# A change to a kernel

A Trainium2 kernel in raw Bass. Each change is traced through the code before it is run; then its result is given, and at the end why.

## The inputs

From the reference program:

~~~python
D_MODEL = 2048
BATCH = 1
SEQ = 256
DEPTH = 1
CHUNK = 64
Q_BLOCK = 128
SB_HEADS = 8
SB_HEAD_DIM = 128
D_SB = SB_HEADS * SB_HEAD_DIM
D_CONV = D_MODEL // 2
CONV_WIDTH = 31
D_FF = 4 * D_MODEL
EPS = 1e-6
IN_SPLITS = (D_SB, D_SB, D_SB, D_CONV, D_CONV, D_MODEL, D_MODEL)
D_IN = sum(IN_SPLITS)
MEM_LEN = 256
RMS_EPS = 1e-6
DN_HEAD_DIM = 128
DN_WIDTH = D_MODEL // 2
DN_HEADS = DN_WIDTH // DN_HEAD_DIM
DN_CONV = 4
DN_CHUNK = 64
RW_HEAD_DIM = 64
RW_WIDTH = D_MODEL - DN_WIDTH
RW_HEADS = RW_WIDTH // RW_HEAD_DIM
RW_DECAY_LORA = 64
RW_AAA_LORA = 64
RW_GATE_LORA = 128
RW_GN_EPS = 64e-5
DN_COLS = 4 * DN_WIDTH + 2 * DN_HEADS
RW_COLS = 3 * RW_WIDTH + RW_DECAY_LORA + RW_AAA_LORA + RW_GATE_LORA
IN_COLS = DN_COLS + RW_COLS
XA_HEADS = 4
XA_HEAD_DIM = 128
XA_WIDTH = XA_HEADS * XA_HEAD_DIM
FFN_HIDDEN = 4 * D_MODEL
_drawn_inputs = setup_inputs
def setup_inputs(seed=0):
    out = dict(first_inputs(seed))
    for name, value in second_inputs(seed + 1).items():
        if name != "x":
            out[name + "_2"] = value
    return out
def setup_inputs(seed=0):
    import zlib
    import numpy as np
    out = dict(_drawn_inputs(seed))
    spreads = {}
    factors = {'g_conv_ln': 3.865,
     'b_conv_ln': 4.654,
     'g_post_mix': 3.362,
     'g_pre_mlp': 3.772,
     'g_post_mlp': 4.06,
     'mix_norm_w_2': 4.854,
     'dn_norm_w_2': 64.0,
     'rw_w2_2': 64.0,
     'rw_a0_2': 5.393,
     'rw_a2_2': 5.964,
     'rw_k_k_2': 64.0,
     'rw_k_a_2': 8.0,
     'rw_ln_w_2': 175.908,
     'rw_ln_b_2': 200.0,
     'xa_norm_w_2': 42.911,
     'mem_norm_w_2': 43.053,
     'ffn_norm_w_2': 35.328,
     'final_norm_w_2': 21.082}
    for name, (base, spread) in spreads.items():
        noise = np.random.default_rng([zlib.crc32(name.encode()), seed]).standard_normal(out[name].shape)
        drawn = base * np.exp(spread * noise) if base else spread * noise
        out[name] = jnp.asarray(drawn.astype(out[name].dtype))
    for name, factor in factors.items():
        out[name] = (out[name] * factor).astype(out[name].dtype)
    return out
~~~

## The kernel

This version passes the check below. Parts that the changes do not touch are left out, as marked.

~~~python
from contextlib import ExitStack
import numpy as np
import concourse.bass as bass
from concourse import mybir
F32 = mybir.dt.float32
F32R = mybir.dt.float32r
ALU = mybir.AluOpType
ACT = mybir.ActivationFunctionType
AX = mybir.AxisListType
P = 128
T = 256
D = 2048
DT = D // P
EPS = 1e-6
PAD = 4
COLS = T + PAD
# ... lines 17 to 39 left out
LEVELS = 7
HALF = P // 2
# ... lines 42 to 47 left out
    before = (i[:, None] < i[None, :]).astype(np.float32)
# ... lines 49 to 51 left out
    return np.concatenate([np.eye(P, dtype=np.float32), np.ones((P, P), np.float32), later, before, big, incl, head],
                          axis=1)
# ... lines 54 to 60 left out
    out.append(np.concatenate([np.eye(HALF, dtype=np.float32)] * 2, axis=0))
    return np.stack(out, axis=1)
# ... lines 63 to 65 left out
        self.k0, self.x_from, self.bias, self.tiles, self.norm = k0, x_from, bias, tiles, norm
        self.tokens = kind in ("tokens", "tokens add")
        self.last = self.tokens and k0 == (FF_PIECES - 1) * D
# ... lines 69 to 71 left out
        self.b0, self.s0, self.sum0, self.sq0 = plan.blocks, plan.slabs, plan.sums, plan.squares
# ... lines 73 to 88 left out
class Steps:
    def __init__(self, sem, names):
        self.sem, self.names, self.n = sem, names, 0
    def at(self, name, r=0):
        return r * len(self.names) + self.names.index(name) + 1
    def done(self, ins, name, r=0):
        self.n += 1
        assert self.at(name, r) == self.n, (name, r, self.names[(self.n - 1) % len(self.names)])
        ins.then_inc(self.sem, 1)
    def wait(self, eng, name, r=0):
        eng.wait_ge(self.sem, self.at(name, r))
# ... lines 100 to 103 left out
def build_program(nc, a, out):
    plan = Plan()
    ctx = ExitStack()
    with ctx:
# ... lines 108 to 115 left out
        def sem(name):
            return ctx.enter_context(nc.semaphore(name))
# ... lines 118 to 130 left out
        work = at("work", [P, 64, COLS], F32)
# ... lines 132 to 141 left out
        def v1(name, i=0):
# ... lines 143 to 181 left out
        att_z, att_zs, att_ln, att_sp, att_s, att_t = [sem("att_" + n) for n in ("z", "zs", "ln", "sp", "s", "t")]
# ... lines 183 to 185 left out
        ln_sum, ln_mid, ln_sq, ln_var, ln_std = [sem("ln_" + n) for n in ("sum", "mid", "sq", "var", "std")]
# ... lines 187 to 195 left out
        def dve_link(ins):
            seq["dve"] += 1
            ins.then_inc(dve_seq, 1)
            nc.vector.wait_ge(dve_seq, seq["dve"])
# ... lines 200 to 203 left out
        def run_blocks(eng, n, unroll, body, after=None, each=None):
# ... lines 205 to 260 left out
        def take_half(act, g, i, v):
# ... lines 262 to 269 left out
            else:
                for t in range(2):
                    c = g.bias + 2 * (i * g.unroll + v) + t
                    ins = nc.scalar.activation(half[:, t], pg[:, par, t, T:2 * T], ACT.Identity,
                                               bias=vec[:, bass.ds(c, 1)])
                ins.then_inc(half_out, 1)
        def gemm_act(act, g, after=None, follows=None, each=None, left=0, after_first=False):
# ... lines 277 to 364 left out
        def gemm_dve(dve, g, after=None, follows=None, each=None, left=0, ahead=None):
# ... lines 366 to 377 left out
        def tokens_slab(pe, g, par, j, slot, s):
            first, last = j == 0, j == g.groups - 1
# ... lines 380 to 395 left out
        def gemm_pe(pe, g, after=None, x_tiles=None, of=None, each=None, begun=0):
# ... lines 397 to 451 left out
        def first_act(act, j):
            act.wait_ge(resid_in[j], 16)
            for k in range(4 * j, 4 * j + 4):
                nc.scalar.activation(xb[:, k, 0:T], resid[:, k], ACT.Copy, scale=v1("g_pre_mix", k)).then_inc(first_hi, 1)
# ... lines 456 to 475 left out
        def norm_root(act, n):
# ... lines 477 to 481 left out
            nc.scalar.activation(rs[:, :], rs[:, :], ACT.Exp, scale=-0.5).then_inc(norm_rs, 1)
# ... lines 483 to 500 left out
        def mem_act(act, k):
# ... lines 502 to 504 left out
            nc.scalar.activation(xb[:, k, 0:T], work[:, MEM + k, PAD:COLS], ACT.Copy,
                                 scale=v2("mem_norm_w_2", k)).then_inc(mem_hi, 1)
# ... lines 507 to 511 left out
        def mem_root_act(act):
# ... lines 513 to 515 left out
            nc.scalar.activation(rs_mem, rs_mem, ACT.Exp, scale=-0.5).then_inc(mem_rs, 1)
# ... lines 517 to 558 left out
        def token_std_act(act, g, n):
# ... lines 560 to 564 left out
            nc.scalar.activation(token_std, token_tot, ACT.Sqrt, scale=1.0 / D, bias=EPS).then_inc(token_sd, 1)
# ... lines 566 to 623 left out
        def gained_act(act, n, m, gain, k):
            nc.scalar.activation(xa[:, k, 0:T], resid[:, k], ACT.Copy, scale=gain(k)).then_inc(norm_hi, 1)
# ... lines 626 to 689 left out
        def y_weight_act(act, k, weight):
            y = work[:, YS + k, PAD:COLS]
            nc.scalar.activation(y, y, ACT.Copy, scale=weight(k)).then_inc(y_weighted, 1)
# ... lines 693 to 711 left out
        def y_scale_dve(dve, e, q, n):
            norm_rs_dve(dve, n)
            dve.wait_ge(y_weighted, DT * e + 4 * q + 4)
            root = rs
            nc.vector.tensor_tensor(y4(q), y4(q), root[:, None, :].to_broadcast([P, 4, T]), ALU.mult).then_inc(y_ready, 1)
# ... lines 717 to 727 left out
        def next_act(act, e, n, q, weight):
            if not e:
                wait_added(act, e, q)
            for k in range(4 * q, 4 * q + 4):
                if e:
                    act.wait_ge(acc_tile, k + 1)
                nc.scalar.activation(xa[:, k, 0:T], resid[:, k], ACT.Copy, scale=weight(k)).then_inc(norm_hi, 1)
# ... lines 735 to 810 left out
        def att_act(act, m):
# ... lines 812 to 817 left out
            if m % 2 == 0:
# ... lines 819 to 825 left out
                act_link(nc.scalar.activation(la[:, :], la[:, :], ACT.Exp, scale=-1.0))
                nc.scalar.activation(la[:, :], la[:, :], ACT.Ln, bias=1.0).then_inc(att_ln, 1)
            else:
                act.wait_ge(att_t, h + 1)
                nc.scalar.activation(la[:, :], zs[:, :], ACT.Exp).then_inc(att_a, 1)
        def att_dve(dve, m):
# ... lines 832 to 838 left out
            if m % 2 == 0:
# ... lines 840 to 844 left out
                dve_link(nc.vector.scalar_tensor_tensor(out=la[:, :], in0=zs[:, :], scalar=0.0, in1=la[:, :],
                                                        op0=ALU.max, op1=ALU.add))
                nc.vector.tensor_tensor(diag(la), diag(la), both("before"), ALU.mult).then_inc(att_sp, 1)
            else:
                dve.wait_ge(att_s, h + 1)
                dve_link(nc.vector.tensor_tensor(zs[:, :], zs[:, :], ps[1][:, 0:3 * P], ALU.subtract))
# ... lines 851 to 869 left out
        def ln_act(act, m):
# ... lines 871 to 873 left out
            if m == 2:
                act.wait_ge(ln_var, 1)
                act_link(nc.scalar.activation(rs[:, :], ps[1][:, 0:T], ACT.Ln, scale=1.0 / CV, bias=EPS))
                nc.scalar.activation(rs[:, :], rs[:, :], ACT.Exp, scale=-0.5).then_inc(ln_std, 1)
            if m in (3, 4):
                act.wait_ge(ln_y, 1)
                for c in range(4 * (m - 3), 4 * (m - 2)):
                    ins = nc.scalar.activation(work[:, 16 + c, PAD:COLS], work[:, TY + c, PAD:COLS], ACT.Sigmoid,
                                               scale=v1("g_conv_ln", c), bias=v1("b_conv_ln", c))
# ... lines 883 to 890 left out
        def ln_dve(dve, m):
# ... lines 892 to 895 left out
            if m == 3:
                dve.wait_ge(ln_y, 1)
                for c in range(8):
                    ins = nc.vector.tensor_scalar(work[:, TK + c, PAD:COLS], work[:, TY + c, PAD:COLS],
                                                  v1("g_conv_ln", c), v1("b_conv_ln", c), ALU.mult, ALU.add)
# ... lines 901 to 910 left out
        def pair(x, m, a0=0, a1=T):
            return x[:, 2 * m:2 * m + 2, a0:a1]
        def gate_act(act, t0, m, done):
            nc.scalar.activation(pair(gates(t0), m), pair(gates(t0), m), ACT.Sigmoid).then_inc(done, 1)
        def merge_act(act, m):
            if m >= 0:
                act.wait_ge(merged, m + 1)
                nc.scalar.activation(pair(xa, m), pair(gates(TGS), m), ACT.Copy).then_inc(merged_hi, 1)
        def merge_dve(dve, m):
            if m >= 1:
                dve.wait_ge(merged_hi, m)
                nc.vector.tensor_tensor(pair(xa, m - 1, T, 2 * T), pair(gates(TGS), m - 1),
                                        pair(xa, m - 1).bitcast(F32), ALU.subtract).then_inc(x_ready, 2)
            if m < 8:
                dve.wait_ge(evacuated, g_cvo.b0 + m + 3)
                nc.vector.tensor_tensor(pair(gates(TGS), m), pair(gates(TGS), m), pair(gates(TGC), m),
# ... lines 927 to 935 left out
        DQ, DK, DV, DZ, RR, RK, RV, RL, RG, GA, GB = 0, 8, 16, 24, 32, 40, 48, 56, 57, 58, 59
        g_dn = Gemm(plan, "dn", w2in, D, 0, 1024, xa, "normed", (work, DQ, PAD), norm=4)
        g_gab = Gemm(plan, "gab", w2in, D, 4096, BW, xa, "normed", (work, GA, PAD), tiles=1, norm=4)
        g_vz = Gemm(plan, "dn vz", w2in, D, 1024, 3072, xa, "normed", (work, DK, PAD), norm=4)
# ... lines 940 to 954 left out
        masks = over("masks", [P, LEVELS, HALF], "work", 60 * COLS * 4)
        dnc = over("dnc", [P, 24, T], "xb", 0)
        slot = lambda name, n: over(name, [P, 8, P], "xb", 4096 * n)
        dn_at_, dn_n, dn_e, dn_v = (slot(f"dn_{x}", n) for n, x in ((0, "attn"), (1, "n"), (6, "e"), (7, "v")))
        dn_xx = over("dn_xx", [P, 2, 2, 4, HALF], "xb", 4096 * 2)
        dn_xt = slot("dn_xt", 3)
        dn_nm, dn_tt = (over(f"dn_{x}", [P, 8, HALF], "xb", 4096 * n) for n, x in ((4, "nm"), (5, "tt")))
        dn_eq = over("dn_eq", [P, 4, P], "xb", 4096 * 2)
# ... lines 963 to 996 left out
        rw_xx = [over(f"rw_xx{c}", [P, 2, 2, 4, HALF], "xa", byte) for c, byte in enumerate((8192, 12288, 28672))]
# ... lines 998 to 1004 left out
        rw_g2 = over("rw_g2", [P, 1024], "xa", 20480)
        xs = over("xs", [P, 8, T], "work", 16 * COLS * 4)
# ... lines 1007 to 1015 stand in the diff
        half4 = lambda n: ps[n][:, 0:T].rearrange("p (b c) -> p b c", b=4)
        upper4 = lambda n: ps[2 * n][:, T:2 * T].rearrange("p (b c) -> p b c", b=4)
        update = lambda n: p4[:, 2 * n:2 * n + 2, T:T + P].rearrange("p x (b c) -> p x b c", b=4)
# ... lines 1019 to 1027 left out
        swapped = ((LOW, HIGH), (HIGH, LOW))
        def inverse_pe(pe, S, r, upper, nm, xx, tt):
            last = LEVELS - 1
# ... lines 1031 to 1037 stand in the diff
                        if l == last:
                            ins = nc.tensor.matmul(half4(2 * n)[LOW, m], lhsT=upper[:, 4 * n + m], rhs=xx[LOW, n, 0, m],
                                                   start=True, stop=True)
                            continue
                        for h, o in swapped:
                            if l:
                                ins = nc.tensor.matmul(half4(2 * n)[o, m], lhsT=nm[l % len(nm)][h, 4 * n + m], rhs=xx[h, n, 0, m],
                                                       start=True, stop=True)
                            else:
                                ins = nc.tensor.matmul(half4(2 * n)[h, m], lhsT=nm[0][h, 4 * n + m], rhs=const("ident")[h, h],
                                                       start=True, stop=True)
                    S.pe.done(ins, f"t{l}{s_}", r)
# ... lines 1050 to 1052 left out
                for s_, (n, four) in FOUR.items():
                    S.act.wait(pe, f"t{l}{s_}", r)
                    for m in range(4):
                        if l == last:
                            ins = nc.tensor.matmul(upper4(n)[LOW, m], lhsT=tt[LOW, 4 * n + m], rhs=xx[LOW, n, 1, m],
# ... lines 1058 to 1065 left out
                    S.pe.done(ins, f"u{l}{s_}", r)
                yield
        def inverse_act(act, S, r, xx, tt, xt):
            yield
            for l in range(1, LEVELS):
                h = slice(0, P) if l + 1 < LEVELS else LOW
                for s_, (n, four) in FOUR.items():
                    S.pe.wait(act, f"t{l}{s_}", r)
                    if l > 1:
                        S.pe.wait(act, f"u{l - 1}{s_}", r)
                    S.act.done(nc.scalar.activation(tt[h, four], half4(2 * n)[h], ACT.Copy), f"t{l}{s_}", r)
                if l + 1 == LEVELS:
                    S.dve.wait(act, f"u{l - 1}b", r)
                    for h, o in swapped:
                        ins = nc.scalar.activation(xt[h, :, h].rearrange("p (n m) c -> p n m c", n=2), xx[o, :, 1], ACT.Copy)
                    S.act.done(ins, "xt", r)
                yield
                yield
        mask = lambda l: masks[:, l, None, :].to_broadcast([P, 4, HALF])
        eye = masks[:, LEVELS - 1, None, :].to_broadcast([P, 4, HALF])
        def inverse_m0_dve(S, r, n_, nm):
            for s_, (n, four) in FOUR.items():
                S.dve.done(nc.vector.tensor_tensor(nm[0][:, four], n_[:, four, LOW], mask(0), ALU.mult), f"m0{s_}", r)
        def inverse_x0_dve(dve, S, r, nm, xx):
            S.dve.wait(dve, "m0b", r)
            for h, o in swapped:
                ins = nc.vector.tensor_tensor(xx[o, :, 1], masks[h, LEVELS - 1, None, None, :].to_broadcast([HALF, 2, 4, HALF]),
                                              nm[0][h].rearrange("p (n m) c -> p n m c", n=2), ALU.subtract)
            dve_link(ins)
        def inverse_dve(dve, S, r, n_, nm, xx, xt):
            last = LEVELS - 1
# ... lines 1097 to 1105 stand in the diff
                if not l:
                    continue
                for s_, (n, four) in FOUR.items():
                    S.dve.wait(dve, f"u{l - 1}{s_}", r)
                    S.pe.wait(dve, f"u{l}{s_}", r)
                    if l < last:
                        x = both_alternate(xx, n, l)
                        ins = nc.vector.tensor_tensor(x, x, update(n).rearrange("p x b (q s) -> p x (b q) s", s=1 << l),
                                                      ALU.subtract)
                    else:
# ... lines 1116 to 1121 stand in the diff
                self.pe, self.dve, self.act = (Steps(sem(f"{name}_{e}"), x) for e, x in
                                               (("pe", pe), ("dve", dve), ("act", act)))
        all4 = p4[:, :, :].rearrange("p a (b c) -> p (a b) c", b=2)
        dn_tap, dn_acc, dn_sig, dn_silu = [sem("dn_" + n) for n in ("tap", "acc", "sig", "silu")]
        z_sig, z_done = sem("z_sig"), sem("z_done")
        dn_block = lambda m: g_dn.b0 + m if m < g_dn.blocks else g_vz.b0 + m - g_dn.blocks
        conv_at = lambda m: {10: 22, 11: 18}.get(m, 2 * m)
        def silu_dve(dve, m):
# ... lines 1130 to 1135 stand in the diff
            for j in range(1, 4):
                for c in (2 * m, 2 * m + 1):
                    acc = dnc[:, conv_at(m) + c % 2]
# ... lines 1139 to 1147 left out
        def tap_act(act, m):
            act.wait_ge(evacuated, dn_block(m) + 3)
            if m == 11:
                act.wait_ge(dn_silu, 10)
            for c in (2 * m, 2 * m + 1):
                ins = nc.scalar.activation(dnc[:, conv_at(m) + c % 2], work[:, c, PAD - 3:PAD - 3 + T], ACT.Copy,
                                           scale=v2("dn_conv_w_2", c))
            ins.then_inc(dn_tap, 1)
        def conv_act(act, m):
            act.wait_ge(dn_acc, m + 1)
            pair = slice(2 * m, 2 * m + 2)
            nc.scalar.activation(work[:, pair, PAD:COLS], dnc[:, conv_at(m):conv_at(m) + 2], ACT.Sigmoid).then_inc(dn_sig, 1)
# ... lines 1160 to 1163 left out
                act.wait_ge(z_done, v)
            nc.scalar.activation(shift_d[:, :, :], z_pair(v), ACT.Sigmoid).then_inc(z_sig, 1)
        def z_dve(dve, v):
# ... lines 1167 to 1174 stand in the diff
                z_dve(dve, v - 9)
        def vz_act(act, v):
            if 1 <= v <= 8:
# ... lines 1178 to 1180 left out
            if v < 8:
                tap_act(act, 4 + v)
            if v == 4:
# ... lines 1184 to 1190 stand in the diff
        def l2_square(act, pair):
            act.wait_ge(dn_silu, pair + 5)
            for h in (2 * pair, 2 * pair + 1):
                ins = nc.scalar.activation(l2_sq(h), work[:, DQ + h:DQ + h + 9:8, PAD:COLS], ACT.Square)
            L2.act.done(ins, f"sq{pair % 2}", pair // 2)
        def l2_sum(pe, b):
            L2.act.wait(pe, "sq1", b)
            for n in range(4):
                ins = nc.tensor.matmul(ps[n].rearrange("p (a b) -> p a b", a=2), lhsT=const("ones"), rhs=l2_sq(4 * b + n),
                                       start=True, stop=True)
            L2.pe.done(ins, "sum", b)
# ... lines 1202 to 1219 stand in the diff
            act.wait_ge(masks_in, 32)
            GT.act.done(nc.scalar.activation(gb, ga, ACT.Sigmoid), "beta")
            GT.dve.wait(act, "dt")
            act_link(nc.scalar.activation(s8, ga, ACT.Abs))
            act_link(nc.scalar.activation(s8, s8, ACT.Exp, scale=-1.0))
            GT.act.done(nc.scalar.activation(s8, s8, ACT.Ln, bias=1.0), "ln")
            GT.act.done(nc.scalar.activation(ea[0:2 * DN_H, :], al[:, 0:1], ACT.Exp), "ea")
            yield from skip(9)
            GT.pe.wait(act, "gc")
            GT.act.done(nc.scalar.activation(eg, ps[3][:, 0:16], ACT.Exp), "eg")
# ... lines 1230 to 1236 left out
        def gates_dve(dve):
# ... lines 1238 to 1241 left out
            GT.act.wait(dve, "ln")
# ... lines 1243 to 1252 left out
            GT.act.wait(dve, "eg")
            GT.dve.done(nc.vector.tensor_copy(gc, ps[3][:, 0:16]), "gc")
            GT.dve.wait(dve, "gc")
# ... lines 1256 to 1262 stand in the diff
            GT.dve.wait(pe, "g")
            GT.act.wait(pe, "beta")
            for c in range(2):
                for n, x in enumerate((s8, gb)):
# ... lines 1267 to 1277 left out
            L2.act.wait(pe, "ln", 0)
            l2_sum(pe, 1)
# ... lines 1280 to 1287 stand in the diff
            return work[:, tile, PAD + c * P:PAD + (c + 1) * P]
        def dn_pe(pe, r):
            H = 4 * r
# ... lines 1291 to 1293 left out
            else:
                L2.act.wait(pe, "ln", 1)
            for n, (hh, c) in enumerate(units):
                col = gc[:, 8 * c + H + hh:8 * c + H + hh + 1]
                nc.tensor.transpose(q2(0, n), col.to_broadcast([P, P]), const("ident"))
            for n, (hh, c) in enumerate(units):
                col = gt[:, 16 + 8 * c + H + hh:16 + 8 * c + H + hh + 1]
                ins = nc.tensor.transpose(q2(2, n), col.to_broadcast([P, P]), const("ident"))
# ... lines 1302 to 1308 stand in the diff
                ins = nc.tensor.matmul(q2(0, n), lhsT=k, rhs=k, start=True, stop=True)
# ... lines 1310 to 1315 stand in the diff
            yield
            DN.dve.wait(pe, "n2", r)
            pe.wait_ge(dn_silu, 10 + 2 * r)
            for n, (hh, c) in enumerate(units):
                ins = nc.tensor.transpose(q2(2, n), chunk(DV + H + hh, c), const("ident"))
            DN.pe.done(ins, "v", r)
            DN.dve.wait(pe, "attn", r)
            for hh in range(4):
                ins = nc.tensor.transpose(q2(0, hh), chunk(DK + H + hh, 0), const("ident"))
# ... lines 1325 to 1327 left out
            yield from inverse_pe(pe, DN, r, dn_n[LOW, :, HIGH], [dn_nm], dn_xx, dn_tt)
            DN.act.wait(pe, "xt", r)
            DN.dve.wait(pe, f"u{LEVELS - 1}b", r)
            for hh in range(4):
                ins = nc.tensor.matmul(q2(0, hh), lhsT=dn_xt[:, 2 * hh], rhs=dn_v[:, 2 * hh], start=True, stop=True)
            DN.pe.done(ins, "v0", r)
            yield
            DN.act.wait(pe, "v0", r)
            for hh in range(4):
                ins = nc.tensor.matmul(q2(1, hh), lhsT=dn_k0[:, hh], rhs=dn_v0[:, hh], start=True, stop=True)
            DN.pe.done(ins, "s1", r)
            yield
            DN.act.wait(pe, "s1", r)
            for hh in range(4):
                ins = nc.tensor.matmul(q2(2, hh), lhsT=chunk(DK + H + hh, 1), rhs=dn_s1[:, hh], start=True, stop=True)
# ... lines 1343 to 1345 left out
            for hh in range(4):
                ins = nc.tensor.matmul(q2(3, hh), lhsT=dn_xt[:, 2 * hh + 1], rhs=dn_v[:, 2 * hh + 1], start=True, stop=True)
# ... lines 1348 to 1353 stand in the diff
                nc.tensor.matmul(o(1), lhsT=dn_s1[:, hh], rhs=chunk(DQ + H + hh, 1), start=True, stop=False)
                ins = nc.tensor.matmul(o(1), lhsT=dn_v1[:, hh], rhs=dn_at_[:, 2 * hh + 1], start=False, stop=True)
            DN.pe.done(ins, "o", r)
            yield
        def dn_act(act, r):
            H = 4 * r
            DN.pe.wait(act, "row", r)
            for n, (hh, c) in enumerate(units):
                col = gc[:, 8 * c + H + hh:8 * c + H + hh + 1]
                ins = nc.scalar.activation(dn_e[:, n], quad(0)[:, n], ACT.Relu, scale=-1.0, bias=col)
            DN.act.done(ins, "min", r)
            DN.act.wait(act, "min", r)
            DN.act.done(nc.scalar.activation(dn_e[:, :, :], dn_e[:, :, :], ACT.Exp, scale=-1.0), "e", r)
            DN.act.done(nc.scalar.activation(dn_eq[:, :, :], quad(0)[:, 1:8:2, :], ACT.Exp), "eq", r)
            yield from skip(4 if r else 5)
            DN.pe.wait(act, "v", r)
            for n, (hh, c) in enumerate(units):
                beta = gt[:, 16 + 8 * c + H + hh:16 + 8 * c + H + hh + 1]
                ins = nc.scalar.activation(dn_v[:, n], quad(2)[:, n], ACT.Copy, scale=beta)
            DN.act.done(ins, "v", r)
            DN.pe.wait(act, "k", r)
            for hh in range(4):
                ins = nc.scalar.activation(dn_k0[:, hh], quad(0)[:, hh], ACT.Copy, scale=dn_e[:, 2 * hh, P - 1:P])
            DN.act.done(ins, "k", r)
            yield
            for i, _ in enumerate(inverse_act(act, DN, r, dn_xx, dn_tt, dn_xt)):
# ... lines 1380 to 1382 left out
            four = lambda n: ps[n].rearrange("p (b c) -> p b c", b=4)
            for name, bank, to in (("v0", 0, dn_v0), ("s1", 1, dn_s1), ("v1", 3, dn_v1)):
                DN.pe.wait(act, name, r)
                DN.act.done(nc.scalar.activation(to[:, :, :], four(bank), ACT.Copy), name, r)
                yield
                if name == "s1":
                    yield
            yield
        def dn_dve(dve, r):
            H = 4 * r
            if not r:
                dve_link(nc.vector.memset(dn_xt[HIGH, :, LOW], 0.0))
            yield
            DN.act.wait(dve, "e", r)
            DN.dve.done(nc.vector.tensor_tensor(dn_e[:, :, :], dn_e[:, :, :],
                                                const("incl")[:, None, :].to_broadcast([P, 8, P]), ALU.mult), "mask", r)
            yield from skip(1 if r else 2)
            DN.dve.wait(dve, "mask", r)
            DN.pe.wait(dve, "kk", r)
            DN.dve.done(nc.vector.tensor_tensor(dn_n[:, :, :], quad(0), dn_e[:, :, :], ALU.mult), "n", r)
            DN.dve.wait(dve, "n", r)
            nc.vector.tensor_tensor(dn_n[LOW], dn_n[LOW], quad(2)[LOW], ALU.mult)
            DN.dve.done(nc.vector.tensor_tensor(dn_n[HIGH, :, LOW], dn_n[HIGH, :, HIGH], quad(2)[HIGH, :, HIGH], ALU.mult),
                        "n2", r)
# ... lines 1407 to 1423 stand in the diff
            DN.pe.wait(dve, "m1", r)
            for hh in range(4):
                ins = nc.vector.scalar_tensor_tensor(out=dn_v[:, 2 * hh + 1], in0=quad(2)[:, hh],
                                                     scalar=nbeg[:, 8 + H + hh:8 + H + hh + 1], in1=dn_v[:, 2 * hh + 1],
# ... lines 1428 to 1430 left out
            yield
            DN.pe.wait(dve, "o", r)
# ... lines 1433 to 1438 stand in the diff
            for j in range(8):
                ins = nc.tensor.matmul(all4[:, j], lhsT=const(ones), rhs=src[:, j], start=True, stop=True)
            return ins
        def dnf_pe(pe):
            yield
            DF.act.wait(pe, "sq")
            DF.pe.done(eight("ones", dn_sq), "sum")
            yield
        def dnf_act(act):
# ... lines 1448 to 1450 left out
            DF.pe.wait(act, "sum")
            DF.act.done(nc.scalar.activation(dn_rr[:, :, :], all4, ACT.Ln, scale=1.0 / 128, bias=EPS), "ln")
            DF.act.wait(act, "ln")
            DF.act.done(nc.scalar.activation(dn_rr[:, :, :], dn_rr[:, :, :], ACT.Exp, scale=-0.5), "root")
            yield
        def dnf_dve(dve):
            yield from skip(3)
            DF.act.wait(dve, "root")
# ... lines 1459 to 1479 left out
        def rest_of(gen):
            for _ in gen:
                pass
        rw_r, rw_k, rw_v = (work[:, t:t + 8, PAD:COLS] for t in (RR, RK, RV))
        RP = Trio("rwp", ["wa0", "wa1", "kk", "bonus", "bt", "vt01", "vt23", "b2"],
                  ["scan0", "scan1", "sc", "k", "kk", "ba", "alpha", "beta", "bonus", "kappa", "rho", "bn", "bn3"],
                  ["tanh", "wa0", "wa1", "kkr", "sq", "kf", "max", "ln", "root", "em", "ep", "bonus", "bt", "kt", "vt01",
# ... lines 1487 to 1494 left out
        def shift_dve(dve, g, first, shifted, m):
            dve.wait_ge(evacuated, g.b0 + m + 3)
            t0 = first + 2 * m
            dve_link(nc.vector.tensor_tensor(shift_d[:, :, :], work[:, t0:t0 + 2, PAD - 1:COLS - 1],
# ... lines 1499 to 1510 left out
        def rw_turn_pe(out, x, odd):
            if not odd:
                return nc.tensor.transpose(out, x, const("ident"))
            for p, h in enumerate((LOW, HIGH)):
                ins = nc.tensor.matmul(out[h], lhsT=x[:, (HIGH, LOW)[p]], rhs=const("ident"), start=True, stop=True)
# ... lines 1516 to 1521 left out
        def rwp_pe(pe):
            DF.act.wait(pe, "ln")
            pe.wait_ge(lora_in, 16 * 4)
            RP.act.wait(pe, "tanh")
            for h in range(2):
                if h:
                    RP.act.wait(pe, "wa0")
                for j in range(4):
                    for n, half_ in enumerate((slice(0, 64), slice(64, P))):
# ... lines 1531 to 1545 left out
            for n, src in enumerate((rw_beta, rw_k)):
# ... lines 1547 to 1553 left out
        def rwp_act(act):
            def gates_in(h):
                RP.pe.wait(act, f"wa{h}")
                for j in range(4):
                    i = 4 * h + j
                    nc.scalar.activation(rw_c[:, 2 * i:2 * i + 2, 1:P + 1], all4[:, j].rearrange("p (c t) -> p c t", c=2),
                                         ACT.Sigmoid, bias=v2("rw_w0_2", i))
                    ins = nc.scalar.activation(rw_a[:, i], all4[:, 4 + j], ACT.Sigmoid, bias=v2("rw_a0_2", i))
# ... lines 1562 to 1570 left out
            for j in range(8):
                ins = nc.scalar.activation(rw_kk[:, j], rw_k[:, j], ACT.Copy, scale=v2("rw_k_k_2", j))
# ... lines 1573 to 1578 left out
            for j in range(8):
                ins = nc.scalar.activation(rw_kf[:, j], rw_a[:, j], ACT.Identity, scale=v2("rw_k_a_2", j),
                                           bias=omka[:, j:j + 1])
# ... lines 1582 to 1584 left out
            RP.act.done(nc.scalar.activation(rw_d[:, :, :], all4, ACT.Relu, bias=-1e-24), "max")
            RP.act.wait(act, "max")
            RP.act.done(nc.scalar.activation(rw_d[:, :, :], rw_d[:, :, :], ACT.Ln, bias=1e-24), "ln")
            yield
            RP.act.wait(act, "ln")
            RP.act.done(nc.scalar.activation(rw_d[:, :, :], rw_d[:, :, :], ACT.Exp, scale=-0.5), "root")
            yield
            RP.dve.wait(act, "sc")
            RP.act.done(nc.scalar.activation(rw_em[:, :, :], rw_c[:, :, :], ACT.Exp, scale=RW_DECAY), "em")
            yield
            RP.dve.wait(act, "k")
            RP.act.done(nc.scalar.activation(rw_ep[:, :, :], rw_c[:, :, :], ACT.Exp, scale=-RW_DECAY), "ep")
# ... lines 1597 to 1605 left out
        def rwp_dve(dve):
# ... lines 1607 to 1627 left out
            RP.act.wait(dve, "root")
# ... lines 1629 to 1663 left out
        TOP = LEVELS - 1
# ... lines 1665 to 1669 left out
        RX = Steps(sem("rw_x0"), ["cut", "eye", "x0"])
# ... lines 1671 to 1690 left out
        def rw_inverse_pe(pe, r):
            x = rw_xx[r % 3]
            for l in range(1, TOP):
                for s_, (n, four) in FOUR.items():
# ... lines 1695 to 1697 left out
                    else:
                        RX.wait(pe, "x0", r)
# ... lines 1700 to 1731 left out
        def rw_inverse_dve(dve, r):
            x = rw_xx[r % 3]
            for l in range(1, TOP):
                yield
                for s_, (n, four) in FOUR.items():
# ... lines 1737 to 1739 left out
                    last = l + 1 == TOP
# ... lines 1741 to 1830 left out
        def tail_pe(pe, r):
# ... lines 1832 to 1841 left out
            RT.act.wait(pe, "s1", r)
# ... lines 1843 to 1927 left out
        def tail_act(act, r):
# ... lines 1929 to 1940 left out
            RT.pe.wait(act, "s1", r)
# ... lines 1942 to 1944 left out
            RT.act.wait(act, "s1", r)
# ... lines 1946 to 2044 left out
        def rwn_pe(pe):
# ... lines 2046 to 2051 left out
            RN.act.wait(pe, "ln")
# ... lines 2053 to 2058 left out
        def rwn_act(act):
# ... lines 2060 to 2065 left out
            RN.act.wait(act, "ln")
# ... lines 2067 to 2070 left out
        def rwn_dve(dve):
# ... lines 2072 to 2076 left out
            RN.act.wait(dve, "root")
# ... lines 2078 to 2093 left out
        XA_ = Trio("xat", ["s0", "v", "p0", "p1", "s1", "o0", "o1", "p2", "o2", "p3", "o3"],
                   ["nmax0", "div0", "div1", "p0", "p1", "nmax1", "lo0", "lo1", "div2", "p2", "div3", "p3", "lo2", "lo3"],
                   ["exp0", "exp1", "v", "hi0", "hi1", "exp2", "exp3", "hi2", "hi3"])
        four = lambda q: slice(4 * q, 4 * q + 4)
        two = lambda h: slice(2 * h, 2 * h + 2)
# ... lines 2099 to 2165 left out
        def xat_exp(act, h):
            XA_.dve.wait(act, f"nmax{h // 2}")
            for i in range(2 * h, 2 * h + 2):
                ins = nc.scalar.activation(xs[:, i], all4[:, i], ACT.Exp, scale=XA_D ** -0.5, bias=xm[:, i:i + 1],
# ... lines 2170 to 2192 left out
        def xat_max(dve, q):
            XA_.pe.wait(dve, f"s{q}")
            dve_link(nc.vector.tensor_reduce(xm[:, four(q)], all4[:, four(q)], AX.X, ALU.max))
            XA_.dve.done(nc.vector.tensor_scalar(xm[:, four(q)], xm[:, four(q)], -XA_D ** -0.5, None, ALU.mult), f"nmax{q}")
        def xat_div(dve, h):
            inverse = xm[:, 8 + 2 * h:10 + 2 * h]
            XA_.act.wait(dve, f"exp{h}")
            dve_link(nc.vector.reciprocal(inverse, inverse))
# ... lines 2201 to 2231 left out
        def _(sp):
# ... lines 2233 to 2249 left out
        def _(pool):
# ... lines 2251 to 2259 left out
                    mem_pool(pool, 2 * k + 1)
            norm_pool(pool, 1, mem_pairs)
            for q in (1, 3):
# ... lines 2263 to 2268 stand in the diff
                pool.dma_start(rw_lw[h][64:P, :], a["rw_a2_2"][:, 512 * h:512 * h + 512]).then_inc(lora_in, 16)
            for r in range(4):
                rw_pool(pool, r)
# ... lines 2272 to 2279 left out
        def _(act):
# ... lines 2281 to 2302 left out
            for c in range(8):
                ins = nc.scalar.activation(work[:, TB + c, PAD:COLS], work[:, TB + c, PAD:COLS], ACT.Sigmoid,
                                           bias=v1("b_in", 32 + c))
# ... lines 2306 to 2350 left out
            root = root_later(act, 2, 3)
            for g, n in zip(ff1, ff1[1:] + [g_dn]):
                gemm_act(act, g, token_beside_act(act, g) if g is ff1[-1] else None, follows=n,
                         each=step_of(root) if g is ff1[0] else None, left=2 if n is g_dn else 0, after_first=n is g_dn)
# ... lines 2355 to 2391 left out
            root = ffn_steps()
            for g, n in zip(ff2, ff2[1:] + [None]):
                gemm_act(act, g, token_beside_act(act, g) if g is ff2[-1] else None, follows=n,
                         each=step_of(root) if g is ff2[0] else None)
# ... lines 2396 to 2398 left out
            for h in range(2):
                x = outs[:, 0, 4 * h:4 * h + 4]
                nc.scalar.activation(x, x, ACT.Copy, scale=token_inv[:, 0:1]).then_inc(out_act, 1)
        @block.vector
        def _(dve):
# ... lines 2404 to 2407 left out
            dve_link(nc.vector.memset(work[:, :, 0:PAD], 0.0))
# ... lines 2409 to 2411 left out
            def first_norm():
                yield from fold_steps(dve, 0, 0)
                yield from skip(11)
                for k in range(DT + 2):
# ... lines 2416 to 2419 left out
                    if k < DT:
                        if k >= 2:
                            dve.wait_ge(x_ready, DT + k - 1)
                        nc.vector.scalar_tensor_tensor(out=x_tmp[:, k % 2], in0=resid[:, k], scalar=v1("g_pre_mix", k),
# ... lines 2424 to 2430 left out
            dve_link(nc.vector.memset(u[:, :, 0:UPAD], 0.0))
            dve.wait_ge(glu_sig, 1)
            for c in range(8):
                ins = nc.vector.scalar_tensor_tensor(out=u[:, c, UPAD:UCOLS], in0=work[:, TA + c, PAD:COLS],
                                                     scalar=v1("b_in", 24 + c), in1=work[:, TB + c, PAD:COLS],
                                                     op0=ALU.add, op1=ALU.mult)
            dve_link(ins)
# ... lines 2438 to 2552 left out
        def _(pe):
# ... lines 2554 to 2652 left out
~~~

## The check

Each version is built for the chip and then run in the instruction-level simulator with its race detector on. The run must end, and the outputs must be finite and agree with the reference within bounds. A version can fail by a data race, a semaphore race, a deadlock, NaN or inf, wrong values, a read of memory that it has not written, or a refusal by the build. The simulator fills memory that was never written with NaN and refuses most reads of bytes that still belong to an earlier tile. The race detector takes semaphore waits and drains, with what follows from them, as order. Queue order serves between TensorE's matmuls and transposes, except in the row-tile case below; on another engine it does not order a compute instruction's write after an earlier compute instruction's read, whatever the distance. It also counts as data races, when nothing orders them, two engines on one PSUM bank and 32-partition quadrant, reads included; two matmuls from different row tiles of one tiling mode into one bank and quadrant; and two Pool instructions in which different Q7 cores both read or both write the same 16 partitions, the cores being counted from each operand's start partition. A wait on an engine's compute instruction covers its earlier compute instructions. Most reads of SBUF or PSUM bytes last written under another tensor's name are refused, padding included.

## Change 1, to the kernel above

~~~diff
--- before.py
+++ after.py
@@ -1007,9 +1007,8 @@
         xp = over("xp", [P, 8, T], "work", 16 * COLS * 4 + 8192)
         xv = over("xv", [P, 4, 2, P], "work", 16 * COLS * 4 + 16384)
         inv_pe = [x + s_ for l in range(LEVELS) for x in ([f"t{l}", f"u{l}"] if l else ["t0"]) for s_ in "ab"]
-        inv_dve = ["m0a", "m0b", "m1a", "u0a", "m1b", "u0b"]
-        for l in range(1, LEVELS):
-            inv_dve += ([f"m{l + 1}a", f"m{l + 1}b"] if l + 2 < LEVELS else []) + [f"u{l}a", f"u{l}b"]
+        inv_dve = ["m0a", "m0b"] + [f"u{l}{s_}" for l in range(LEVELS) for s_ in "ab"]
+        inv_pool = [f"m{l}{s_}" for l in range(1, LEVELS - 1) for s_ in "ab"]
         inv_act = [f"t{l}{s_}" for l in range(1, LEVELS) for s_ in "ab"] + ["xt"]
         FOUR = {"a": (0, slice(0, 4)), "b": (1, slice(4, 8))}
         LOW, HIGH = slice(0, HALF), slice(HALF, P)
@@ -1031,7 +1030,7 @@
             for l in range(LEVELS):
                 for s_, (n, four) in FOUR.items():
                     if l < last:
-                        S.dve.wait(pe, f"m{l}{s_}", r)
+                        (S.pool if l else S.dve).wait(pe, f"m{l}{s_}", r)
                     if l:
                         S.dve.wait(pe, f"u{l - 1}{s_}", r)
                     for m in range(4):
@@ -1097,9 +1096,6 @@
             for l in range(LEVELS):
                 for s_, (n, four) in FOUR.items():
                     S.pe.wait(dve, f"t{l}{s_}", r)
-                    if l + 1 < last:
-                        S.dve.done(nc.vector.tensor_tensor(nm[0][:, four], n_[:, four, LOW], mask(l + 1), ALU.mult),
-                                   f"m{l + 1}{s_}", r)
                     if not l:
                         S.dve.done(nc.vector.tensor_tensor(xx[:, n, 0], eye, half4(2 * n), ALU.subtract), f"u0{s_}", r)
                 yield
@@ -1116,6 +1112,11 @@
                         ins = nc.vector.tensor_scalar(xt[LOW, four, HIGH], upper4(n)[LOW], -1.0, None, ALU.mult)
                     S.dve.done(ins, f"u{l}{s_}", r)
                 yield
+        def mask_pool(pool, S, r, l, n_, nm):
+            S.dve.wait(pool, "n2", r)
+            for s_, (n, four) in FOUR.items():
+                S.pe.wait(pool, f"t{l - 1}{s_}", r)
+                S.pool.done(nc.gpsimd.tensor_tensor(nm[0][:, four], n_[:, four, LOW], mask(l), ALU.mult), f"m{l}{s_}", r)
         class Trio:
             def __init__(self, name, pe, dve, act, pool=None):
                 self.pool = Steps(sem(f"{name}_pool"), pool) if pool else None
@@ -1130,6 +1131,12 @@
             pair = slice(2 * m, 2 * m + 2)
             dve.wait_ge(dn_sig, m + 1)
             nc.vector.tensor_tensor(work[:, pair, PAD:COLS], work[:, pair, PAD:COLS],
+                                    dnc[:, conv_at(m):conv_at(m) + 2], ALU.mult).then_inc(dn_silu, 1)
+        def silu_pool(pool, m):
+            pair = slice(2 * m, 2 * m + 2)
+            pool.wait_ge(dn_sig, m + 1)
+            pool.wait_ge(dn_silu, m)
+            nc.gpsimd.tensor_tensor(work[:, pair, PAD:COLS], work[:, pair, PAD:COLS],
                                     dnc[:, conv_at(m):conv_at(m) + 2], ALU.mult).then_inc(dn_silu, 1)
         def conv_dve(dve, m):
             dve.wait_ge(dn_tap, m + 1)
@@ -1167,8 +1174,6 @@
             dve.wait_ge(z_sig, v + 1)
             nc.vector.tensor_tensor(z_pair(v), z_pair(v), shift_d[:, :, :], ALU.mult).then_inc(z_done, 1)
         def vz_dve(dve, v):
-            if 1 <= v <= 8:
-                silu_dve(dve, 3 + v)
             if v < 8:
                 conv_dve(dve, 4 + v)
             if v >= 9:
@@ -1184,7 +1189,8 @@
                 l2_square(act, 3)
             if v >= 9:
                 z_act(act, v - 9)
-        L2 = Trio("l2", ["sum"], ["done"], ["sq0", "sq1", "ln", "root"])
+        L2 = Trio("l2", ["sum"], ["k"], ["sq0", "sq1", "ln", "root"], ["q"])
+        L2K = Steps(sem("l2_k1"), ["k"])
         GT = Trio("gates2", ["t", "gc"], ["dt", "soft", "g", "t", "gc", "nbeg"], ["beta", "ln", "ea", "eg"])
         l2_rn = work[:, RV:RV + 8, PAD:COLS]
         l2_sq = lambda h: work[:, RR + 2 * h:RR + 2 * h + 2, PAD:COLS]
@@ -1202,18 +1208,29 @@
         def l2_log(act, b):
             L2.pe.wait(act, "sum", b)
             if b:
-                L2.dve.wait(act, "done", b - 1)
+                L2.dve.wait(act, "k", b - 1)
+                L2.pool.wait(act, "q", b - 1)
             L2.act.done(nc.scalar.activation(l2_rn, all4, ACT.Ln, bias=EPS), "ln", b)
         def l2_root(act, b):
             L2.act.wait(act, "ln", b)
-            L2.act.done(nc.scalar.activation(l2_rn, l2_rn, ACT.Exp, scale=-0.5), "root", b)
-        def l2_scale(dve, b):
-            L2.act.wait(dve, "root", b)
-            dve.wait_ge(dn_silu, 2 * b + 6)
-            q, k = (work[:, t + 4 * b:t + 4 * b + 4, PAD:COLS] for t in (DQ, DK))
-            nc.vector.scalar_tensor_tensor(out=q, in0=q, scalar=128 ** -0.5, in1=l2_rn[:, 0:8:2],
-                                           op0=ALU.mult, op1=ALU.mult)
-            L2.dve.done(nc.vector.tensor_tensor(k, k, l2_rn[:, 1:8:2], ALU.mult), "done", b)
+            q, k = l2_rn[:, 0:8:2], l2_rn[:, 1:8:2]
+            nc.scalar.activation(q, q, ACT.Exp, scale=-0.5, bias=float(-0.5 * np.log(128.0)))
+            L2.act.done(nc.scalar.activation(k, k, ACT.Exp, scale=-0.5), "root", b)
+        def l2_scale_k_dve(dve):
+            L2.act.wait(dve, "root", 0)
+            dve.wait_ge(dn_silu, 6)
+            k = work[:, DK:DK + 4, PAD:COLS]
+            L2.dve.done(nc.vector.tensor_tensor(k, k, l2_rn[:, 1:8:2], ALU.mult), "k", 0)
+        def l2_scale_q_pool(pool, b):
+            L2.act.wait(pool, "root", b)
+            pool.wait_ge(dn_silu, 2 * b + 6)
+            q = work[:, DQ + 4 * b:DQ + 4 * b + 4, PAD:COLS]
+            L2.pool.done(nc.gpsimd.tensor_tensor(q, q, l2_rn[:, 0:8:2], ALU.mult), "q", b)
+        def l2_scale_k_pool(pool):
+            L2.act.wait(pool, "root", 1)
+            pool.wait_ge(dn_silu, 8)
+            k = work[:, DK + 4:DK + 8, PAD:COLS]
+            L2K.done(nc.gpsimd.tensor_tensor(k, k, l2_rn[:, 1:8:2], ALU.mult), "k")
         ga, gb, s8 = work[0:2 * DN_H, GA, PAD:COLS], work[0:2 * DN_H, GB, PAD:COLS], dn_s8[0:2 * DN_H, :]
         def gates_act(act):
             blocks_out(act, g_gab)
@@ -1256,7 +1273,7 @@
             GT.dve.done(nc.vector.scalar_tensor_tensor(out=nbeg, in0=gt[:, 16:32], scalar=-1.0, in1=eg, op0=ALU.mult,
                                                        op1=ALU.mult), "nbeg")
             yield from skip(10)
-            l2_scale(dve, 0)
+            l2_scale_k_dve(dve)
             yield from skip(4)
         def gates_pe(pe):
             yield from skip(5)
@@ -1280,8 +1297,8 @@
             yield from skip(2)
         DN = Trio("dn",
                   ["row", "kk", "kq", "v", "k"] + inv_pe + ["v0", "s1", "m1", "v1", "o"],
-                  ["mask", "n", "n2", "attn", "qg"] + inv_dve + ["rhs1", "o"],
-                  ["min", "e", "eq", "v", "k"] + inv_act + ["v0", "s1", "v1"])
+                  ["mask", "n", "n2", "attn"] + inv_dve + ["rhs1", "o"],
+                  ["min", "e", "eq", "v", "k"] + inv_act + ["v0", "s1", "v1"], ["qg"] + inv_pool)
         quad = lambda n: p4[:, n:n + 2, :].rearrange("p a (b c) -> p (a b) c", b=4)
         units = [(hh, c) for hh in range(4) for c in range(2)]
         def chunk(tile, c):
@@ -1302,7 +1319,9 @@
             DN.pe.done(ins, "row", r)
             yield from skip(2 if r else 3)
             if not r:
-                L2.dve.wait(pe, "done", 0)
+                L2.dve.wait(pe, "k", 0)
+            else:
+                L2K.wait(pe, "k")
             DN.act.wait(pe, "eq", r)
             for n, (hh, c) in enumerate(units):
                 k = chunk(DK + H + hh, c)
@@ -1310,6 +1329,7 @@
             DN.pe.done(ins, "kk", r)
             yield
             DN.dve.wait(pe, "n", r)
+            L2.pool.wait(pe, "q", r)
             for n, (hh, c) in enumerate(units):
                 ins = nc.tensor.matmul(q2(0, n), lhsT=chunk(DK + H + hh, c), rhs=chunk(DQ + H + hh, c), start=True, stop=True)
             DN.pe.done(ins, "kq", r)
@@ -1348,6 +1368,7 @@
             DN.pe.done(ins, "v1", r)
             yield
             DN.act.wait(pe, "v1", r)
+            DN.pool.wait(pe, "qg", r)
             for hh in range(4):
                 o = lambda c: p4[:, hh // 2, (hh % 2) * T + c * P:(hh % 2) * T + (c + 1) * P]
                 nc.tensor.matmul(o(0), lhsT=dn_v0[:, hh], rhs=dn_at_[:, 2 * hh], start=True, stop=True)
@@ -1407,17 +1428,13 @@
             DN.pe.wait(dve, "kq", r)
             DN.dve.done(nc.vector.tensor_tensor(dn_at_[:, :, :], quad(0), dn_e[:, :, :], ALU.mult), "attn", r)
             yield
-            DN.act.wait(dve, "eq", r)
-            q1 = work[:, DQ + H:DQ + H + 4, PAD + P:COLS]
-            DN.dve.done(nc.vector.tensor_tensor(q1, q1, dn_eq[:, :, :], ALU.mult), "qg", r)
-            yield
-            DN.dve.wait(dve, "qg", r)
+            yield
+            DN.dve.wait(dve, "n2", r)
+            dve.wait_ge(dn_silu, 10)
             inverse_m0_dve(DN, r, dn_n, [dn_nm])
             inverse_x0_dve(dve, DN, r, [dn_nm], dn_xx)
             yield
-            for i, _ in enumerate(inverse_dve(dve, DN, r, dn_n, [dn_nm], dn_xx, dn_xt)):
-                if i == 5 and not r:
-                    l2_scale(dve, 1)
+            for _ in inverse_dve(dve, DN, r, dn_n, [dn_nm], dn_xx, dn_xt):
                 yield
             yield
             yield
@@ -1433,6 +1450,31 @@
             DN.dve.done(nc.vector.tensor_copy(work[:, DQ + H:DQ + H + 4, PAD:COLS],
                                               p4[:, 0:2, :].rearrange("p a (b c) -> p (a b) c", b=2)), "o", r)
             yield
+        def decayed_q_pool(pool, r):
+            H = 4 * r
+            DN.act.wait(pool, "eq", r)
+            DN.pe.wait(pool, "kq", r)
+            L2.pool.wait(pool, "q", r)
+            q1 = work[:, DQ + H:DQ + H + 4, PAD + P:COLS]
+            DN.pool.done(nc.gpsimd.tensor_tensor(q1, q1, dn_eq[:, :, :], ALU.mult), "qg", r)
+        def dn_pool(pool):
+            for m in range(4, 8):
+                silu_pool(pool, m)
+            l2_scale_q_pool(pool, 0)
+            silu_pool(pool, 8)
+            silu_pool(pool, 9)
+            decayed_q_pool(pool, 0)
+            for l in range(1, LEVELS - 1):
+                mask_pool(pool, DN, 0, l, dn_n, [dn_nm])
+                if l == 2:
+                    silu_pool(pool, 10)
+                if l == 4:
+                    silu_pool(pool, 11)
+                    l2_scale_k_pool(pool)
+            l2_scale_q_pool(pool, 1)
+            decayed_q_pool(pool, 1)
+            for l in range(1, LEVELS - 1):
+                mask_pool(pool, DN, 1, l, dn_n, [dn_nm])
         DF = Trio("dnf", ["sum"], ["o1", "o2", "lo"], ["sq", "ln", "root", "hi"])
         dn_o = work[:, DQ:DQ + 8, PAD:COLS]
         def eight(ones, src):
@@ -2263,6 +2305,7 @@
                 y_add_pool(pool, 0, q)
             blocks_out(pool, g_mv)
             pool.dma_start(a["kv"], work[:, 0:8, PAD:COLS]).then_inc(kv_out, 16)
+            dn_pool(pool)
             pool.wait_ge(dn_silu, 12)
             for h in range(2):
                 pool.dma_start(rw_lw[h][0:64, :], a["rw_w2_2"][:, 512 * h:512 * h + 512]).then_inc(lora_in, 16)
~~~

### Trace

1. Hunks in order.
- Names: `inv_dve` loses m1..m5, and a new `inv_pool` takes them.
- `inverse_pe`: the m wait moves to `S.pool` for l ≥ 1.
- `inverse_dve` loses its mask products, and `mask_pool` does them on Pool into `nm[0]` (`dn_nm`).
- New `silu_pool` on `dn_silu`; `vz_dve` loses silu 4..11.
- L2: DVE "done" becomes "k" (DVE), "q" (Pool) and `L2K`; the factor 128^-0.5 moves into the bias of an Exp.
- `gates_dve` calls `l2_scale_k_dve`. The `DN` lists move "qg" to Pool.
- `dn_pe` gains waits on `L2K`, "q" and "qg".
- `dn_dve` loses the eq wait, the q1 product and the qg wait, and gains waits on "n2" and `dn_silu` 10. It also loses `l2_scale(dve, 1)`.
- New `decayed_q_pool` and `dn_pool`; the Pool block calls `dn_pool(pool)`.

2. Step counts. `Steps.at` goes by position in the list. DN Pool: "qg", m1a, m1b, ..., m5a, m5b, which is 11 per round. `dn_pool` issues decayed_q (r=0), ten masks, decayed_q (r=1), ten masks. That gives 1, 2..11, 12, 13..22 and matches. DVE: mask, n, n2, attn, m0a, m0b, u0a, u0b, ..., u6b, rhs1, o. `inverse_dve` now issues only u after the m0 pair, so the order agrees. L2 Pool "q" has b=0 and 1, and `L2K` has one step. No assertion in `done` fails on these.

3. `dn_silu`: can Pool's increments mix with those of DVE? `silu_pool(4)` waits for `dn_silu` 4, which are the four earlier DVE blocks, and each later one waits for m. The increments form a chain. `pool.wait_ge(dn_silu, m)` closes this.

4. The L2 scale. exp(-0.5·ln + (-0.5·ln 128)) is 128^-0.5 · root, the former factor. `l2_rn[:, 0:8:2]` serves q and `1:8:2` serves k, as before. `l2_log(1)` overwrites `l2_rn` after waits on k 0 and q 0, the two readers of round 0. Whether a bias constant of this value needs to be registered is not shown. The Pool operands are all in SBUF: `work`, `dnc`, `dn_eq`, `dn_n`, `dn_nm`, `masks`. The rule that GpSimd has no PSUM access is kept.

5. Reads of q and k on PE. r=0: kk waits for k 0, and kq waits for q 0. r=1: kk waits for `L2K`, and kq for q 1. The "qg" write of q1 on Pool waits for PE "kq", so the kq matmuls have read q. The matmul with `rhs=chunk(DQ + H + hh, 1)` comes after `DN.pool.wait(pe, "qg", r)`. These close.

6. Byte ranges under `xb`. `dnc` is 24 tiles of 1024 B, 0..24575. `dn_eq` is [P, 4, 128] fp32, 2048 B, at 8192..10239. `dn_xx` is [P, 2, 2, 4, 64] fp32, 4096 B, at 8192..12287. The two share bytes. In `dn_xx` the first free dim steps 2048 B and the second 1024 B, so `xx[:, 0, 1]` is bytes 9216..10239, the upper half of `dn_eq` (its heads 2 and 3).

7. Who orders the `dn_eq` read before the `dn_xx` write? The old DVE code read `dn_eq` in the q1 product, signalled "qg", then did `DN.dve.wait(dve, "qg", r)` before `inverse_m0_dve` and `inverse_x0_dve`. The wait went with the removed block. Now the read is `nc.gpsimd.tensor_tensor(q1, q1, dn_eq[:, :, :], ALU.mult)` on Pool. DVE has only `DN.dve.wait(dve, "n2", r)` and `dve.wait_ge(dn_silu, 10)`.

8. Does `dn_silu` ≥ 10 cover it? Increment 10 comes from `silu_pool(9)`. In `dn_pool`, `decayed_q_pool(pool, 0)` stands after it. A wait on an engine's compute instruction covers earlier ones only, so the read lies outside. DVE then issues m0a, m0b, waits m0b, and writes `xx[o, :, 1]`. No printed wait on that path names `DN.pool`; the next user of "qg" is PE before "o", and the first "m1" wait is PE's at l=1. For r=1 `dn_silu` is still compared with 10, and `decayed_q_pool(pool, 1)` is again unwaited by DVE. So Pool's read of bytes 9216..10239 and DVE's write of them are unordered. Depending on timing, Pool could also meet another tensor's name there.

9. The next place: `dn_nm` itself. `inverse_x0_dve` reads `nm[0][h]`, all 8 units, on DVE after m0b. `mask_pool` at l=1 waits for "n2" and PE t0a, then writes `nm[0][:, 0:4]`. PE t0a waits only for m0a (`if l < last`, l=0), with `u` waits only `if l`. Is x0 ordered before t0a? Its completion goes to `dve_seq` through `dve_link(ins)`, which only DVE is shown waiting for. The old m1a came on DVE after that link, so it was ordered; on Pool it is not. Even t0b needs only m0b, and x0 is issued after m0b. This is a second unordered write against a read, in both rounds.

10. Later masks. m2 writes `nm` after t1, and t1 waits for m1 and u0. u0 follows x0 on DVE, so later trips no longer touch the x0 read. In `dn_n`, Pool's read for m5 finishes before PE t5, which the DVE u5 chain follows before the r=1 "n" write. Closed.

11. `silu_pool(8)` reads `dnc` tiles 16 and 17 (16384..18431), where `dn_nm` lies. m0a on DVE writes there after `dn_silu` 10, which covers silu 8. `silu_pool(11)` reads tiles 18 and 19, and `silu_pool(10)` reads 22 and 23. `dn_tt` takes 20480..22527, tiles 20 and 21. No overlap.

12. Could a cycle stop the run first? `tap_act(11)` waits for `dn_silu` 10, so for silu 9 on Pool, which stands after `l2_scale_q_pool(0)` and its wait for root 0 on Act. Where Act issues `l2_root(act, 0)` relative to `vz_act(7)` is left out. That line cannot be judged, and it remains the main rival to a race.

13. Weighing. The missing order in steps 7 and 8 holds on every schedule in which DVE and Pool get there. Step 9 adds a second hazard of the same kind. A deadlock rests on unseen interleaving. A refused read under another name needs an unlucky timing. The forecast is a data race between Pool's read of `dn_eq` and DVE's write of `dn_xx`.

Verdict before the run: it fails with a data race (chance of passing: 4 in 100).

### Result

The version failed with a data race.

~~~text
RaceCondition: Single-core race (core 0)
WRITE(dn_xx_73) without proper synchronization with prior op READ(dn_eq_77) which is Pool instruction #68, but this WRITE is only synchronized with Pool instructions through #67.
Prior Instruction I-3177 :  PL TensorTensor wait:S[l2_pool]>=1 out=[dt.float32@work_59_set+132:[[16640, 128], [260, 4], [1, 128]]] in=[dt.float32@work_59_set+132:[[16640, 128], [260, 4], [1, 128]], dt.float32@dn_eq_77_set:[[512, 128], [1, 512]]] op=AluOpType.mult  update:S[dn_pool]++1
Current Instruction I-10357 : DVE TensorTensor wait:S[dn_dve]>=6 out=[dt.float32@dn_xx_73_set+65792:[[1024, 64], [512, 2], [1, 256]]] in=[dt.float32@masks_67_set+384:[[448, 64], [0, 2], [0, 4], [1, 64]], dt.float32@dn_nm_75_set:[[512, 64], [1, 512]]] op=AluOpType.subtract 
~~~

## Trying a fix

Steps 7 and 8 found this: Pool #68 is `decayed_q_pool(pool, 0)` reading `dn_eq_77`, #67 is `silu_pool(9)`, and I-10357 is x0 writing `dn_xx_73`. DVE must wait for "qg". Step 9's `dn_nm` hazard also needs an edge, from x0 to Pool's first mask.

~~~diff
--- before.py
+++ after.py
@@ -1114,5 +1114,5 @@
                 yield
         def mask_pool(pool, S, r, l, n_, nm):
-            S.dve.wait(pool, "n2", r)
+            S.dve.wait(pool, "n2" if l > 1 else "u0a", r)
             for s_, (n, four) in FOUR.items():
                 S.pe.wait(pool, f"t{l - 1}{s_}", r)
@@ -1431,4 +1431,5 @@
             yield
             DN.dve.wait(dve, "n2", r)
+            DN.pool.wait(dve, "qg", r)
             dve.wait_ge(dn_silu, 10)
             inverse_m0_dve(DN, r, dn_n, [dn_nm])
~~~

DVE now waits for the Pool read of `dn_eq` in each round, before any `dn_xx` write. Pool's first mask waits for "u0a", which DVE issues after x0 has completed through `dve_link`. "u0a" needs PE t0a and no Pool mask, so no cycle appears, and no step count changes. The remaining risk is another `dnc`, `l2_rn` or `work` reader moved to Pool whose old DVE order was used in left-out lines. A pass is likely. Chance of passing: 82 in 100.

The patched version passed the check.

The run confirms that both edges together build, end and agree with the reference; no run tested either alone, so the need for the "u0a" wait rests on the code, and the patched version was not run on a chip. The patch cures the fault. It gives up some overlap: the m0 products, which do not touch `dn_eq`, also wait for "qg", and Pool's first mask waits for the "u0a" subtraction.

## Why change 1 failed

The rule comes from the check: a wait on an engine's compute instruction covers its earlier compute instructions, not a later one. Before the change, DVE itself read `dn_eq` and waited for its own "qg" before `inverse_x0_dve`.

A chip is exposed too. The Trainium skill's big-picture page says that engines run independently and that unsynchronised access to the same memory is a real hazard, so the decay factors can be overwritten before Pool reads them.

The trace in hindsight. The forecast was right. Steps 7 and 8 decided it.

Step 9's second hazard, Pool's m1 write of `dn_nm` against DVE's x0 read, follows from the printed waits but was not reported in the failing run. The patched version orders the pair through "u0a", which DVE issues after x0.

Step 12 rested on left-out Act lines. The pass settles that doubt: silu 9 still stands behind `l2_scale_q_pool(pool, 0)` in the patched version, and the run ends. It also settles step 4's question about the Exp bias, which builds.

To carry over. When an instruction moves to another engine and its self-wait is deleted, list every later write to the bytes it reads and every later access to the bytes it writes, under all overlaid names. Check that each is ordered after that instruction, for example by a wait on it or, where it is a compute instruction, on a later compute instruction of its engine, or through a chain of waits that includes one of these. A wait on an instruction issued before it is not enough. Do the same for the reads that the moved writes used to follow on the old engine.
